# A change to a kernel

A Trainium2 kernel in Tile. Each change is traced through the code before it is run; then its result is given, and at the end why.

## The inputs

From the reference program:

~~~python
D_MODEL = 1024
BATCH = 1
SEQ = 1024
DEPTH = 1
DEC_BATCH = 8
DEC_SEQ = 1
PAST_LEN = 4096
PAGE_SIZE = 128
MIX_WIDTH = D_MODEL
MLA_HEADS = 8
MLA_HEAD_DIM = 64
ROPE_DIM = 32
KV_LORA = D_MODEL // 4
ATTN_WIDTH = MLA_HEADS * MLA_HEAD_DIM
CONV_CH = MIX_WIDTH - ATTN_WIDTH
CONV_K = 31
CONV_STATE = CONV_K - 1
MEM_TOKENS = 256
MEM_HEADS = 4
MEM_HEAD_DIM = D_MODEL // MEM_HEADS
D_FF = 4 * D_MODEL
Q_BLOCK = 128
ROPE_BASE = 10000.0
LN_EPS = 1e-5
ALPHA = (2.0 * DEPTH) ** 0.25
BETA = (8.0 * DEPTH) ** -0.25
Q_COLS = MLA_HEADS * (MLA_HEAD_DIM + ROPE_DIM)
IN_COLS = Q_COLS + KV_LORA + ROPE_DIM + 2 * CONV_CH
MLA_SCALE = (MLA_HEAD_DIM + ROPE_DIM) ** -0.5
MEM_SCALE = MEM_HEAD_DIM ** -0.5
kernel_name = 'hymba_mla_conformer_deepnorm_decoder_step'
_first_inputs = setup_inputs
_narrow_inputs = setup_inputs
~~~

The reference program's inputs, by name, type and shape:

~~~text
x_prompt: float32 [1, 1024, 1024]
x_sample: float32 [8, 1, 1024]
cache_ckv: float32 [1, 320, 128, 256]
cache_krope: float32 [1, 320, 128, 32]
state_conv: float32 [1, 8, 30, 512]
cache_mem_k: float32 [1, 8, 256, 4, 256]
cache_mem_v: float32 [1, 8, 256, 4, 256]
page_table: int32 [8, 32]
mem_prompt: float32 [1, 256, 1024]
w_in: float32 [1, 1024, 2080]
kv_norm_g: float32 [1, 256]
w_uk: float32 [1, 256, 8, 64]
w_uv: float32 [1, 256, 8, 64]
conv_w: float32 [1, 31, 512]
conv_b: float32 [1, 512]
conv_ln_g: float32 [1, 512]
conv_ln_b: float32 [1, 512]
w_o: float32 [1, 1024, 1024]
ln1_g: float32 [1, 1024]
ln1_b: float32 [1, 1024]
w_xq: float32 [1, 1024, 1024]
w_xk: float32 [1, 1024, 1024]
w_xv: float32 [1, 1024, 1024]
w_xo: float32 [1, 1024, 1024]
ln2_g: float32 [1, 1024]
ln2_b: float32 [1, 1024]
w_up: float32 [1, 1024, 4096]
w_down: float32 [1, 4096, 1024]
ln3_g: float32 [1, 1024]
ln3_b: float32 [1, 1024]
~~~

## The kernel

This version passes the check below. Parts that the changes do not touch are left out, as marked.

~~~python
from contextlib import ExitStack
import numpy as np
import concourse.bass as bass
import concourse.tile as tile
from concourse import bass_isa, mybir
from concourse._compat import with_exitstack
F32 = mybir.dt.float32
F32R = mybir.dt.float32r
BF16 = mybir.dt.bfloat16
I32 = mybir.dt.int32
AF = mybir.ActivationFunctionType
ALU = mybir.AluOpType
# ... lines 13 to 15 left out
P = 128
D = 1024
KD = D // P
S = 1024
NTL = S // P
DB = 8
NT = S + DB
CH = NT // 3
H = 8
HD = 64
RD = 32
QD = HD + RD
LAT = 256
CC = 512
NCT = CC // P
# ... lines 31 to 33 left out
MHD = 256
FF = 4096
NF = FF // P
# ... lines 37 to 51 left out
HT = NT // 2
TCH = ((0, 252), (252, HT))
NPAIR = NF // 2
KG = 2
NBLOCK = 2
# ... lines 57 to 96 left out
def decoder_step(ctx: ExitStack, tc: tile.TileContext, I: dict, O: dict):
    nc = tc.nc
    V, A, G, T = nc.vector, nc.scalar, nc.gpsimd, nc.tensor
    def pool(name, bufs=1, side="left", space=None):
# ... lines 101 to 105 left out
    class Banks:
# ... lines 107 to 109 left out
        def tile(self, shape, dtype, tag, name):
            b = self.of[tag].pop(0)
            self.of[tag].append(b)
            bank_order.remove(b)
            bank_order.append(b)
            return bank_pool.tile(shape, dtype, tag=f"bank{b}", bufs=1, name=name)
    def ff(ap):
        return ap.bitcast(F32)
    def cast(eng, dst, src):
        if eng == "a":
            return A.copy(dst, src)
        if eng == "v":
            return V.tensor_copy(dst, src)
        return G.tensor_scalar(dst, src, 1.0, 1.0, op0=ALU.mult, op1=ALU.mult)
    def lows(eng, dst, src, hi):
        return (V if eng == "v" else G).tensor_tensor(dst, src, ff(hi), op=ALU.subtract)
# ... lines 126 to 131 left out
    SP = 32
    def sample_rows(pool_, XH, XL):
        xs = pool_.tile([P, KD, SP + DB], F32R, name="xs")
        G.memset(ff(xs), 0.0)
        V.tensor_copy(xs[:, :, 0:DB], XH[:, :, S:NT])
        V.tensor_copy(xs[:, :, SP:], XL[:, :, S:NT])
        return xs
    def mm2(out, l, rh, rl, start, stop):
        T.matmul(out[:SP + DB], l, rh, start=start, stop=False)
        T.matmul(out[:SP + DB], l, rl, start=False, stop=stop)
    kp = ctx.enter_context(pool("const"))
    ident = kp.tile([P, P], F32, name="ident")
    nc.sync.dma_start(ident, I["k_ident"])
# ... lines 145 to 168 left out
    with ExitStack() as c1:
# ... lines 170 to 175 left out
        def to_T(src, rows, dh, dl, c0, he="a", le="v"):
# ... lines 177 to 189 left out
        utail, usn = mix[:CONV_S, 2, :CC], mix[SP:SP + DB, 2, :CC]
        wp = c1.enter_context(pool("w1", side="right"))
        WCOL = LAT + RD
        def load_w(cols, apart=False):
            parts, c = [], 0
            for a, n in cols:
                parts.append((c, a, n))
                c += n
            raws, hs_, ls_ = [], [], []
            for g in range(2):
                raws.append(wp.tile([P, 4, WCOL], F32, tag="raw", bufs=2, name="wraw"))
                hs_.append(wp.tile([P, 4, WCOL], F32R, tag="wh", bufs=4, name="wh"))
                ls_.append(wp.tile([P, 4, WCOL], F32R, tag="wl", bufs=4, name="wl"))
            for ps_ in [[p] for p in reversed(parts)] if apart else [parts]:
                for g in range(2):
                    for c, a, n in ps_:
                        nc.sync.dma_start(
                            raws[g][:, :, c:c + n],
                            I["w_in"][0, g * 512:(g + 1) * 512, a:a + n].rearrange("(k p) c -> p k c", p=P))
# ... lines 209 to 214 left out
        def load_x(tiles):
            for i in tiles:
                rows = P if i < NTL else DB
                xin = p0.tile([P, D], F32, tag="xin", bufs=4, name="xin")
                src = I["x_prompt"][0, i * P:(i + 1) * P, :] if i < NTL else I["x_sample"].rearrange("b t d -> (b t) d")
                nc.sync.dma_start(xin[:rows], src)
                to_T(xin, rows, XH, XL, i * P)
        def small_loads():
            for n, nm in enumerate(("conv_b", "conv_ln_g", "conv_ln_b")):
                nc.sync.dma_start(cvec[:, n, :], I[nm].rearrange("o (c p) -> p (o c)", p=P))
            nc.sync.dma_start(rope.rearrange("p a b c -> p (a b c)"), I["k_rope"])
            nc.sync.dma_start(kvg, I["kv_norm_g"].rearrange("o c -> (o c)").partition_broadcast(P))
            poff = p0.tile([P, 5], F32, name="poff")
            nc.sync.dma_start(poff, I["k_poff"])
            pexp = p0.tile([NPG, P], F32, name="pexp")
            nc.sync.dma_start(pexp, I["k_pexp"])
            pti = p0.tile([NPG, DB], I32, name="pti")
            nc.sync.dma_start(pti, I["page_table"].rearrange("b g -> g b"))
# ... lines 233 to 239 left out
            nc.sync.dma_start(cwn, I["conv_w"].rearrange("o k c -> (o k) c"))
# ... lines 241 to 244 left out
            stn = I["state_conv"].rearrange("o b k c -> (o b k) c")
# ... lines 246 to 262 left out
        for ct in range(NCT):
            wh, wl = w_next if ct == 0 else glu_w(ct)
            u = up.tile([P, CK - 1 + NT], F32, tag="u", bufs=4, name="u")
            us_.append(u)
            V.memset(u[:, 0:CK - 1], 0.0)
            for c in range(3):
# ... lines 269 to 273 left out
                for dst, w0 in ((pb, P), (pa, 0)):
                    for k in range(KD):
                        mm3(dst, wh(k, slice(w0, w0 + P)), wl(k, slice(w0, w0 + P)), XH[:, k, cols], XL[:, k, cols],
                            k == 0, k == KD - 1)
                sg = wp.tile([P, CH], F32, tag="tmp", bufs=2, name="sg")
# ... lines 279 to 291 left out
        nc.sync.dma_start(O["new_conv_s"][0, :, 0:CK - 2, :], I["state_conv"][0, :, 1:CK - 1, :])
# ... lines 293 to 306 left out
        xs = sample_rows(wp, XH, XL)
        wh, wl = load_w([(C0, LAT + RD)])
        for i in range(NTL + 1):
            rows, c0 = (P, i * P) if i < NTL else (DB, S)
            dst = cn[:, i, :] if i < NTL else cs
# ... lines 312 to 318 left out
            if i == NTL:
                ts = wp.tile([P, WCOL], F32, tag="tmp", bufs=2, name="ts")
                A.copy(ts[:DB], t[SP:SP + DB])
                V.tensor_tensor(ts[:DB], t[:DB], ts[:DB], op=ALU.add)
                t = ts
            sq = wp.tile([P, LAT], F32, tag="tmp", bufs=2, name="sq")
            ss = wp.tile([P, 1], F32, tag="ss", bufs=2, name="ss")
            A.activation(sq[:rows], t[:rows, 0:LAT], AF.Square, accum_out=ss[:rows])
            r = rstd_of(wp, ss[:rows], rows, 1.0 / LAT, "rs")
            A.copy(dst[:rows, LAT:], t[:rows, LAT:])
            V.scalar_tensor_tensor(dst[:rows, 0:LAT], t[:rows, 0:LAT], r[:rows], kvg[:rows], op0=ALU.mult, op1=ALU.mult)
            tmp = wp.tile([P, 1, RD], F32, tag="rt", bufs=2, name="rt")
            rotate(G, dst[:rows, None, LAT:], 1, tmp[:rows], rows, i)
            if i < NTL:
                nc.sync.dma_start(O["new_ckv_p"][0, 0, c0:c0 + P, :], dst[:, 0:LAT])
                nc.sync.dma_start(O["new_krope_p"][0, 0, c0:c0 + P, :], dst[:, LAT:])
            else:
                nc.sync.dma_start(O["new_ckv_s"][0, :, 0, :], dst[:, 0:LAT])
                nc.sync.dma_start(O["new_krope_s"][0, :, 0, :], dst[:, LAT:])
        for un in range(3):
            wh, wl = load_w([(un * 256, 256)])
            for i in range(NTL + 1):
                rows, c0 = (P, i * P) if i < NTL else (DB, S)
                dst = qn[:, i, :] if i < NTL else qs
# ... lines 343 to 350 left out
                A.copy(dst[:rows, cols], t[:rows] if i < NTL else t[SP:SP + DB])
                if i == NTL:
                    V.tensor_tensor(dst[:, cols], t[:DB], dst[:, cols], op=ALU.add)
                if un == 2:
                    tmp = wp.tile([P, H, RD], F32, tag="tmp", bufs=2, name="rtq")
                    rotate(V, dst[:rows].rearrange("p (h c) -> p h c", c=QD)[:, :, HD:], H, tmp[:rows], rows, i)
        for ct, u in enumerate(us_):
            cut = (512, 512, 256, 256)[ct]
            if cut:
                acc = mixC[:, ct, 0:cut]
                G.tensor_scalar(acc, u[:, 0:cut], convw[:, ct, 0:1], cvec[:, 0, ct:ct + 1], op0=ALU.mult, op1=ALU.add)
                for j in range(1, CK):
                    w = wp.tile([P, S // 2], F32, tag="tap", bufs=2, name="tap")
# ... lines 364 to 374 left out
        rows, c0 = (P, i * P) if i < NTL else (DB, S)
# ... lines 376 to 394 left out
    with ExitStack() as c3:
# ... lines 396 to 398 left out
        nc.sync.dma_start(mf, I["k_mask"])
        def lat_weights(nm):
            raw = ap_.tile([P, 2, H * HD], F32, tag="pr", bufs=5, name=nm + "raw")
            nc.sync.dma_start(raw, I[nm].rearrange("o (k p) h d -> p (o k) (h d)", p=P))
            wh = ap_.tile([P, 2, H * HD], F32R, name=nm + "h")
            wl = ap_.tile([P, 2, H * HD], F32R, name=nm + "l")
            split(wh, wl, raw, "p", "v")
# ... lines 406 to 430 left out
        def values(h4):
            v = ap_.tile([P, NTL, 4, 2, HD], F32R, tag="vhl", bufs=1, name="vhl")
            hc = slice(h4 * 4 * HD, (h4 + 1) * 4 * HD)
            for i in range(NTL):
                t = ps.tile([P, 4, HD], F32, tag="pv", name="tv")
                tf = t.rearrange("p a b -> p (a b)")
                for k in range(2):
                    ic = slice(i * P, (i + 1) * P)
                    mm3(tf, LH[:, k, ic], LL[:, k, ic], uvh[:, k, hc], uvl[:, k, hc], k == 0, k == 1)
                split(v[:, i, :, 0, :], v[:, i, :, 1, :], t)
            vhl[h4] = v
        def keys(h):
            for g in range(2):
                t = ps.tile([P, 512], F32, tag="pv", name="tk")
                cols = slice(g * 512, (g + 1) * 512)
                hc = slice(h * HD, (h + 2) * HD)
                for k in range(2):
                    mm3(t, ukh[:, k, hc], ukl[:, k, hc], LH[:, k, cols], LL[:, k, cols], k == 0, k == 1)
# ... lines 449 to 464 left out
        def scores(h, i):
# ... lines 466 to 473 left out
            for b in range(nbk):
# ... lines 475 to 482 left out
                scs.append((sc, n))
# ... lines 484 to 495 left out
        def weights(h, i):
# ... lines 497 to 520 left out
            if i % 4 == 3:
                o = os_.pop((h, g))
                dst = mixA[(h % 2) * HD:(h % 2 + 1) * HD, h // 2, g * 512:(g + 1) * 512]
                mla_end.append(A.copy(dst, o[HD:]))
                V.tensor_tensor(dst, o[:HD], dst, op=ALU.add)
# ... lines 526 to 554 left out
    with ExitStack() as c2:
# ... lines 556 to 562 left out
        ckv = I["cache_ckv"].rearrange("o n (s t) l -> (o n s) (t l)", t=8)
        krc = I["cache_krope"].rearrange("o n (s t) r -> (o n s) (t r)", t=32)
# ... lines 565 to 568 left out
        def gather_part(b, c):
            raw = (dp if b % 2 else ra).tile([P, 8, LAT], F32, tag="raw", bufs=4 + (b % 2 == 0), name="craw")
            G.indirect_dma_start(raw.rearrange("p t l -> p (t l)"), None, ckv,
                                 bass.IndirectOffsetOnAxis(ap=idx[:, b, c:c + 1], axis=0))
            raws.setdefault(b, []).append(raw)
# ... lines 574 to 577 left out
        nc.sync.dma_start(uk, I["w_uk"].rearrange("o (k p) h d -> p (o k) (h d)", p=P))
# ... lines 579 to 607 left out
        nc.sync.dma_start(summ, I["k_summ"])
# ... lines 609 to 723 left out
                on = dp.tile([P, 2, H], F32, tag="on", bufs=2, name="on")
# ... lines 725 to 730 left out
        def memory_in():
            for m in range(2):
                for g in range(2):
                    xin = pm.tile([P, 512], F32, tag="kwl", bufs=3, name="min")
                    nc.sync.dma_start(xin, I["mem_prompt"][0, m * P:(m + 1) * P, g * 512:(g + 1) * 512])
# ... lines 736 to 739 left out
        def memory_kv(h, wname, oname):
            acc = ps.tile([P, 2, MHD], F32, tag="mk", name="mk")
            for q in range(4):
                raw = pm.tile([P, 2, MHD], F32, tag="kwl", bufs=3, name="kraw")
                wh = pm.tile([P, 2, MHD], F32R, tag="kwh", bufs=2, name="kwh")
                nc.sync.dma_start(raw, I[wname][0, q * 256:(q + 1) * 256, h * MHD:(h + 1) * MHD]
                                  .rearrange("(k p) c -> p k c", p=P))
                wl = pm.tile([P, 2, MHD], F32R, tag="kwl", bufs=3, name="kwl")
                split(wh, wl, raw, "p", "v")
# ... lines 749 to 771 left out
        with tc.manual_schedule(engines={mybir.EngineType.PE}):
            for n in range(len(halves) + 3):
# ... lines 774 to 783 left out
                if n >= 3:
                    v = values(*halves[n - 3])
                    if next(v, ends) is not ends:
                        ends.append(v)
                if 1 <= n <= len(halves) and halves[n - 1][1]:
                    soft.append(softmax(halves[n - 1][0]))
# ... lines 790 to 800 left out
    spill = ctx.enter_context(tc.tile_pool(name="spill", bufs=1, space=DRAM))
    X1 = spill.tile([NT, D], F32, name="X1")
    X2 = spill.tile([NT, D], F32, name="X2")
# ... lines 804 to 809 left out
    def load_square(wp, nm, hp=None, **slot):
        out, last = [], {}
        whs = hp.tile([P, KD, D], F32R, name=f"{nm}h", **slot) if hp else None
        for k in range(KD):
            raw = wp.tile([P, D], F32, tag=f"l{k + 1}", name=f"{nm}r{k}")
            nc.sync.dma_start(raw, I[nm][0, k * P:(k + 1) * P, :])
            wh = whs[:, k] if hp else wp.tile([P, D], F32R, name=f"{nm}h{k}")
            wl = wp.tile([P, D], F32R, tag=f"l{k}", name=f"{nm}l{k}")
            last.update(split(wh, wl, raw, "pa"[k % 2], "v"))
            out.append((wh, wl))
# ... lines 820 to 825 left out
    def load_gb(pl, n):
        gb = pl.tile([P, 2, D], F32, name=f"gb{n}")
        for j, s in enumerate("gb"):
            nc.sync.dma_start(gb[:, j, :], I[f"ln{n}_{s}"].rearrange("o c -> (o c)").partition_broadcast(P))
        return gb
    def normalise(dst, src, mv, r, gb, rows, cols=slice(0, D)):
        V.scalar_tensor_tensor(dst, src, mv[:rows, 0:1], gb[:rows, 0, cols], op0=ALU.subtract, op1=ALU.mult)
        V.scalar_tensor_tensor(dst, dst, r[:rows], gb[:rows, 1, cols], op0=ALU.mult, op1=ALU.add)
# ... lines 834 to 846 left out
    def project_norm(ps, pl, wts, last, residual, gb, keep, order, npre, first, mid):
        def product(tiles):
# ... lines 849 to 853 left out
            for i in tiles:
                x = pl.tile([P, D], F32, tag="x", bufs=3, name="x")
                nc.sync.dma_start(x[:tile_cols(i)[0]], residual(i))
                rs.append(x)
                acc.append([ps.tile([P, 512], F32, tag="mm", name="po") for _ in range(2)])
# ... lines 859 to 868 left out
            for i, x, ts in zip(tiles, rs, acc):
                rows, _ = tile_cols(i)
                for n, t in enumerate(ts):
                    cols = slice(n * 512, (n + 1) * 512)
                    V.scalar_tensor_tensor(x[:rows, cols], x[:rows, cols], ALPHA, t[:rows], op0=ALU.mult, op1=ALU.add)
                    if i == NTL:
                        V.tensor_tensor(x[:rows, cols], x[:rows, cols], t[SP:SP + DB], op=ALU.add)
# ... lines 876 to 891 left out
    def x_in(i):
        return I["x_prompt"][0, i * P:(i + 1) * P, :] if i < NTL else I["x_sample"].rearrange("b t d -> (b t) d")
    with ExitStack() as c4:
        ps = Banks(mm=6, tr=2)
        wp = c4.enter_context(pool("wo", side="left"))
# ... lines 897 to 899 left out
        def sample_mix():
            uv = pl.tile([P, 2, H * HD], F32, tag="x", bufs=3, name="uvn")
            nc.sync.dma_start(uv, I["w_uv"].rearrange("o (k p) h d -> p (o k) (h d)", p=P))
# ... lines 903 to 914 left out
        with tc.issue_after(tail["pa"].ins), tc.issue_after(tail["pv"].ins):
            for i in range(3):
                split_mix(i)
            wts, last = load_square(wp, "w_o")
# ... lines 919 to 924 left out
        def load_xq(h):
            xp = xqs[h % 2]
            wh, wl = xp.tile([P, KD, 256], F32R, tag="wh", name="xwh"), []
            for g in range(2):
                ks = slice(NCT * g, NCT * g + NCT)
                raw = (xqs[1] if h else wp).tile([P, NCT, 256], F32, tag="raw" if h else "l8", name="xwr")
                nc.sync.dma_start(raw, I["w_xq"][0, g * 512:(g + 1) * 512, h * 256:(h + 1) * 256]
                                  .rearrange("(k p) c -> p k c", p=P))
                wl.append(xp.tile([P, NCT, 256], F32R, tag=f"l{g}", name="xwl"))
                split(wh[:, ks], wl[g], raw, "p", "v")
            return wh, wl
        xws = []
        project_norm(ps, pl, wts, last, x_in, gb, X1, ORD4, 3, None, lambda: (sample_mix(), xws.append(load_xq(0))))
# ... lines 938 to 967 left out
    with ExitStack() as c5:
        ps = Banks(mm=4, sq=1, qb=2, tr=1)
        ks = c5.enter_context(pool("ks", side="right"))
        xqs.append(c5.enter_context(pool("wxq2", side="right")))
        q2ab = mp.tile([P, 4, 2, NT], F32R, tag="m", name="q2ab")
        def sample_scores(h):
# ... lines 974 to 978 left out
            for g in range(4):
                kt = ks.tile([P, 2, 2, MHD], F32, tag="kt", bufs=3, name="kt")
                for j in range(2):
                    nc.sync.dma_start(kt[:, j], I["cache_mem_k"][0, 2 * g + j, :, h, :].rearrange("(m p) d -> p m d", p=P))
# ... lines 983 to 992 left out
        for h in range(MH):
            qh, qlo = (q2ab[:, 2 * h + j] if h < 2 else qx.tile([P, 2, NT], F32R, name=f"q2{j}{h}") for j in range(2))
            Q2.append((qh, qlo))
# ... lines 996 to 1013 left out
    with ExitStack() as c6:
# ... lines 1015 to 1043 left out
        def sample_values(b):
            if b == 0:
                acc.extend(ps.tile([64, 512], F32, tag="oa", name="oa") for _ in range(2))
            for m in range(2):
                w = pz[:, b, m].rearrange("p a h b -> p (a h b)")
                for n in range(2):
                    vr = pl.tile([P, 512], F32, tag="vsr", bufs=3, name="vsr")
                    nc.sync.dma_start(vr, I["cache_mem_v"][0, b, m * P:(m + 1) * P, 2 * n:2 * n + 2].rearrange("p h d -> p (h d)"))
                    vh = pl.tile([P, 512], F32R, tag="vsh", bufs=3, name="vsh")
                    vl = pl.tile([P, 512], F32R, tag="vsl", bufs=3, name="vsl")
                    split(vh, vl, vr, "p", "v")
                    T.matmul(acc[n], w, vh, start=(b == 0 and m == 0), stop=False)
                    T.matmul(acc[n], w, vl, start=False, stop=(b == DB - 1 and m == 1))
        for h in range(MH):
            kh, kl, vh, vl = kv
            qh, qlo = Q2[h]
            for g in range(2):
                pth = pl.tile([P, 2, 512], F32R, tag="pxh", bufs=2, name="pxh")
                ptl = pl.tile([P, 2, 512], F32R, tag="pxl", bufs=2, name="pxl")
                for ii in range(2):
                    sc = ps.tile([P, 2, MT], F32, tag="sc", name="scx")
                    for j in range(2):
                        i = 4 * g + 2 * ii + j
                        for e in range(2):
                            ic = slice(i * P, (i + 1) * P)
                            mm3(sc[:, j, :], qh[:, e, ic], qlo[:, e, ic], kh[:, e, :], kl[:, e, :], e == 0, e == 1)
                    nm = pl.tile([P, 2], F32, tag="nm", bufs=4, name="nmx")
                    V.reduce_max(nm, sc, axis=AX.X, negate=True)
                    pr = pl.tile([P, 2, MT], F32, tag="prx", bufs=3, name="prx")
                    sm = pl.tile([P, 2], F32, tag="smx", bufs=4, name="smx")
                    for j in range(2):
                        A.activation(pr[:, j, :], sc[:, j, :], AF.Exp, bias=nm[:, j:j + 1], scale=1.0, accum_out=sm[:, j:j + 1])
                    V.reciprocal(sm, sm)
                    for j in range(2):
                        G.tensor_scalar(pr[:, j, :], pr[:, j, :], sm[:, j:j + 1], 1.0, op0=ALU.mult, op1=ALU.mult)
                    t = ps.tile([P, 2, 2, P], F32, tag="tr", name="tpx")
                    for m in range(2):
                        for j in range(2):
                            T.transpose(t[:, m, j, :], pr[:, j, m * P:(m + 1) * P], ident)
                    tv = t.rearrange("p m j c -> p m (j c)")
                    cols = slice(ii * 256, (ii + 1) * 256)
                    split(pth[:, :, cols], ptl[:, :, cols], tv)
                for e in range(2):
                    o = ps.tile([P, 512], F32, tag="ov", name="ov")
                    for m in range(2):
                        ec = slice(e * P, (e + 1) * P)
                        mm3(o, vh[:, m, ec], vl[:, m, ec], pth[:, m, :], ptl[:, m, :], m == 0, m == 1)
                    split(XH[:, 2 * h + e, g * 512:(g + 1) * 512], XL[:, 2 * h + e, g * 512:(g + 1) * 512], o)
                if g == 0 and h + 1 < MH:
                    kv = load_kv(h + 1)
                if 2 * h + g == 1:
                    sample_softmax()
                elif 2 * h + g > 1:
                    sample_values(vb.pop(0))
        for b in vb:
            sample_values(b)
        oba = kp.tile([64, 768], F32, tag="qs", name="oba")
        obb = kp.tile([64, 256], F32, tag="cs", name="obb")
        A.copy(oba[:, 0:512], acc[0])
        A.copy(oba[:, 512:], acc[1][:, 0:256])
        A.copy(obb, acc[1][:, 256:])
        hxp.__exit__(None, None, None)
        sxp.__exit__(None, None, None)
        qxp.__exit__(None, None, None)
    with ExitStack() as c7:
        ps = Banks(mm=6, tr=2)
        wp = c7.enter_context(pool("wxo", side="left"))
        ufp = pool("wu", side="right")
        uf = ufp.__enter__()
        uwp = pool("wus", side="right")
        us2 = uwp.__enter__()
        pl = c7.enter_context(pool("p7", side="right"))
        wts, last = load_square(wp, "w_xo", mp, tag="m")
        gb = load_gb(pl, 2)
        def x1_of(i):
            rows, c0 = tile_cols(i)
            return X1[c0:c0 + rows, :]
        def sample_out():
            t = ps.tile([P, KD, 64], F32, tag="tr", name="tos")
            for k in range(KD):
                src = oba[:, k * P:(k + 1) * P] if k < 6 else obb[:, (k - 6) * P:(k - 5) * P]
                T.transpose(t[:, k, :], src, ident[:64, :64])
            os_ = pl.tile([P, KD, DB], F32, name="os")
            ol_ = pl.tile([P, KD, DB], F32, name="ol")
            for h in range(MH):
                ks = slice(2 * h, 2 * h + 2)
                A.copy(ol_[:, ks, :], t[:, ks, 32 + h * DB:32 + (h + 1) * DB])
                V.tensor_tensor(os_[:, ks, :], t[:, ks, h * DB:(h + 1) * DB], ol_[:, ks, :], op=ALU.add)
            split(XH[:, :, S:NT], XL[:, :, S:NT], os_, "v", "v")
        uraw, usum, uw = {}, {}, {}
# ... lines 1134 to 1150 stand in the diff
                    t = uf.tile([P, 4, P], F32, tag=f"s{n}", name=f"us{n}")
                    G.tensor_tensor(t, x, y, op=op)
                    usum[p, n] = t
                if q == 6:
                    summed(1, a21, a22, ALU.add)
                    summed(2, usum[p, 1], a11, ALU.subtract)
                elif q == 7:
                    summed(3, a11, a21, ALU.subtract)
                elif q == 3:
                    summed(4, a12, usum[p, 2], ALU.subtract)
                src = {1: a11, 2: a12, 4: a22, 11: a11, 12: a12, 21: a21, 22: a22}.get(q)
                if src is None:
                    src = usum[p, {3: 4, 5: 1, 6: 2, 7: 3}[q]]
                w = us2.tile([P, 2, 4, P], F32R, tag="w", bufs=4, name="uhl")
                split(w[:, 0], w[:, 1], src)
                uw[p, q] = w[:, 0], w[:, 1]
                yield
        upw = up_weights()
        project_norm(ps, pl, wts, last, x1_of, gb, X2, ORD7, 3, sample_out, lambda: [next(upw) for _ in range(4)])
    hc = {(q, g): spill.tile([P, KG, HT], F32, name=f"hc{q}{g}") for q in range(1, 8) for g in range(NPAIR // KG)}
    p8p = pool("p8")
    wp = p8p.__enter__()
    T1H, T1L = (wp.tile([P, 4, HT], F32R, name=n) for n in ("T1H", "T1L"))
    p8tp = pool("p8t")
    wt = p8tp.__enter__()
    for q in (6, 5, 1):
        for _ in range(2):
            wt.tile([P, HT], F32, tag=f"s{q}", bufs=2, name=f"s{q}")
    p8ep = pool("p8e", side="right")
    we = p8ep.__enter__()
    TT = mp.tile([P, 4, 4, HT], F32R, tag="m", name="TT")
    T2H, T2L, T3H, T3L = (TT[:, n] for n in range(4))
    up_, lo_ = slice(0, 4), slice(4, 8)
    def differences(a, b):
        w, q = b - a, slice(a - HT, b - HT)
        def whole(n, ks, cols):
            t = we.tile([P, 4, TCH[0][1]], F32, tag=f"d{n}", name=f"d{n}")[:, :, :w]
            if cols is not None:
                V.tensor_tensor(t, ff(XH[:, ks, cols]), ff(XL[:, ks, cols]), op=ALU.add)
            return t
        x11, x12, x22 = whole(0, up_, q), whole(1, up_, slice(a, b)), whole(2, lo_, slice(a, b))
        V.tensor_tensor(x11, x12, x11, op=ALU.subtract)
        t2 = whole(3, None, None)
        V.tensor_tensor(t2, x22, x11, op=ALU.subtract)
        split(T2H[:, :, q], T2L[:, :, q], t2)
        split(T1H[:, :, q], T1L[:, :, q], x11)
        V.tensor_tensor(x12, x22, x12, op=ALU.subtract)
        split(T3H[:, :, q], T3L[:, :, q], x12)
    def last_difference(a, b):
        w, q = b - a, slice(a - HT, b - HT)
        t = we.tile([P, 4, TCH[0][1]], F32, tag="d2", name="d2")[:, :, :w]
        V.tensor_tensor(t, ff(XH[:, lo_, q]), ff(XL[:, lo_, q]), op=ALU.add)
        V.tensor_tensor(t, t, ff(T2H[:, :, q]), op=ALU.subtract)
        V.tensor_tensor(t, t, ff(T2L[:, :, q]), op=ALU.subtract)
        split(XH[:, up_, a:b], XL[:, up_, a:b], t)
    first, second = slice(0, HT), slice(HT, NT)
    moving = {1: (XH[:, up_, first], XL[:, up_, first]), 2: (XH[:, lo_, first], XL[:, lo_, first]),
              3: (XH[:, lo_, second], XL[:, lo_, second]), 4: (XH[:, up_, second], XL[:, up_, second]),
              5: (T1H, T1L), 6: (T2H, T2L), 7: (T3H, T3L)}
    ps = Banks(a=4, b=2, c=2)
    acc, part, hh = {}, {}, {}
    def each(ts):
        return [(t[:, 0:b - a], slice(a, b)) for t, (a, b) in zip(ts, TCH)]
    def square(p, n, ts, other=None):
        x = wp.tile([P, HT], F32, tag="x", bufs=2, name="hx")
        h = wp.tile([P, HT], F32, tag=f"h{n}", name=f"h{n}")
        if other is None:
            for t, c in each(ts):
                A.activation(x[:, c], t, AF.Relu)
            V.tensor_tensor(h, x, x, op=ALU.mult)
        else:
            for t, c in each(ts):
                V.tensor_tensor(x[:, c], t, other[:, c], op=ALU.add)
            V.scalar_tensor_tensor(h, x, 0.0, x, op0=ALU.max, op1=ALU.mult)
# ... lines 1225 to 1231 stand in the diff
            out(m, t)
        if n == 11:
            out(2, hh[p, 11])
        elif n == 22:
            out(5, hh[p, 22])
            summed(1, 11, 22, ALU.add)
        elif n == 12:
            summed(3, 12, 22, ALU.subtract)
            summed(6, 11, 12, ALU.add)
        elif n == 21:
            summed(4, 21, 11, ALU.subtract)
            summed(7, 21, 22, ALU.add)
    def up(p, q):
        wh, wl = uw.pop((p, q))
        mh, ml = moving[q]
        bank = "abcacaa"[q - 1]
        if q in (1, 2, 5):
            acc[p, bank] = [ps.tile([P, 512], F32, tag=bank, name=f"u{bank}") for _ in TCH]
        ts = acc[p, bank]
        for t, (a, b) in zip(ts, TCH):
            for k in range(4):
                mm3(t[:, 0:b - a], wh[:, k, :], wl[:, k, :], mh[:, k, a:b], ml[:, k, a:b],
                    k == 0 and q in (1, 2, 5), k == 3, q in (6, 7, 3, 4))
        if q in (1, 5, 6):
            s_ = wt.tile([P, HT], F32, tag=f"s{q}", bufs=2, name=f"s{q}")
            for t, c in each(ts):
                A.copy(s_[:, c], t)
            part[p, q] = s_
        else:
            n = {2: 11, 7: 22, 3: 12, 4: 21}[q]
            square(p, n, ts, None if q == 4 else part.pop((p, {2: 1, 7: 5, 3: 6}[q])))
            outputs(p, n)
    def up_blocks(p):
        for j in range(2):
            for i in range(2):
                ts = [ps.tile([P, 512], F32, tag="bc"[i] if j else "a", name="ub") for _ in TCH]
                for t, (a, b) in zip(ts, TCH):
                    cols = slice(j * HT + a, j * HT + b)
                    for k in range(KD):
                        wh, wl = uw[p, 10 * (i + 1) + k // 4 + 1]
                        mm3(t[:, 0:b - a], wh[:, k % 4, :], wl[:, k % 4, :], XH[:, k, cols], XL[:, k, cols],
                            k == 0, k == KD - 1)
                square(p, 10 * (i + 1) + j + 1, ts)
                if j and p + 1 < NBLOCK:
# ... lines 1276 to 1282 stand in the diff
            if p == 0:
                for c0 in parts:
                    differences(*c0)
        for _ in range(3):
            next(upw)
# ... lines 1288 to 1293 stand in the diff
    p8tp.__exit__(None, None, None)
    p8p.__exit__(None, None, None)
    xtbp.__exit__(None, None, None)
    YT = mp.tile([P, KD, NT], F32, tag="m", name="YT")
    NGR = NPAIR // KG
    with ExitStack() as c9:
        sp2 = c9.enter_context(pool("st2", side="right"))
        a6p = c9.enter_context(pool("a6"))
        a6 = {}
        for nm in ("ah1", "al1", "bh1", "bl1", "br1", "br0", "bh0", "bl0", "ah0", "al0"):
            sp2.tile([P, KG, HT], F32 if nm[1] == "r" else F32R, tag=nm, name=nm[:2])
        turn = {}
# ... lines 1306 to 1313 stand in the diff
                              .rearrange("(k p) c -> p k c", p=P))
# ... lines 1315 to 1328 stand in the diff
            return hi, lo
        def squares(q, g, cols):
            w = cols[1] - cols[0]
            r = in_turn("br")[:, :, :w]
            nc.sync.dma_start(r, hc[q, g][:, :, cols[0]:cols[1]])
            hi, lo = in_turn("bh")[:, :, :w], in_turn("bl")[:, :, :w]
            split(hi, lo, r)
            return hi, lo
        GOES = {3: ((0, 1, 1), (1, 1, 1)), 5: ((0, 1, 1), (0, 0, -1)), 1: ((0, 0, 1), (1, 1, 1)), 2: ((1, 0, 1), (1, 1, -1)),
                4: ((0, 0, 1), (1, 0, 1)), 7: ((0, 0, 1),), 6: ((1, 1, 1),)}
        begun = set()
        def evict(q, m, t, a, b):
            src = t
            if len(GOES[q]) == 2 and a and q != 3:
                src = a6p.tile([P, HT // 2 + 6], F32, tag="ev", bufs=4, name="ev")[:, :b - a]
                A.copy(src, t)
            for i, j, sign in GOES[q]:
                y = YT[:, 4 * i + m, j * HT + a:j * HT + b]
                if (i, j, m, a) not in begun:
                    begun.add((i, j, m, a))
                    if q == 3 and i == 0:
                        V.tensor_copy(y, src)
                    else:
                        A.mul(y, src, float(sign))
                else:
                    V.tensor_tensor(y, y, src, op=ALU.add if sign > 0 else ALU.subtract)
        y2 = None
        def norm_of(i):
            rows, c0 = tile_cols(i)
            y = us2.tile([P, 2, 512], F32, tag="w", bufs=4, name="y")
            xr = y2.tile([P, 2, 512], F32, tag="xr", bufs=3, name="xr")
            nc.sync.dma_start(xr[:rows], X2[c0:c0 + rows, :].rearrange("r (g c) -> r g c", c=512))
            st = y2.tile([P, 8], F32, tag="st", bufs=3, name="nst")
            for g in range(2):
                t = ps.tile([P, 512], F32, tag="tr", name="ty")
                for k in range(4):
                    T.transpose(t[:rows, k * P:(k + 1) * P], YT[:, 4 * g + k, c0:c0 + rows], ident)
                V.scalar_tensor_tensor(y[:rows, g], xr[:rows, g], ALPHA, t[:rows], op0=ALU.mult, op1=ALU.add,
                                       accum_out=st[:rows, g:g + 1])
                if g == 0:
                    yield
            nm, r = st[:rows, 4:5], st[:rows, 5:6]
            V.tensor_tensor(nm, st[:rows, 0:1], st[:rows, 1:2], op=ALU.add)
            V.tensor_scalar(nm, nm, -1.0 / D, 0.0, op0=ALU.mult, op1=ALU.add)
            for g in range(2):
                A.activation(xr[:rows, g], y[:rows, g], AF.Square, bias=nm, scale=1.0, accum_out=st[:rows, 2 + g:3 + g])
            V.tensor_tensor(r, st[:rows, 2:3], st[:rows, 3:4], op=ALU.add)
            V.tensor_scalar(r, r, 1.0 / D, EPS, op0=ALU.mult, op1=ALU.add)
            G.tensor_tensor(r, r, mhalf[:rows], op=ALU.pow)
            dst = O["y_p"][0, c0:c0 + rows, :] if i < NTL else O["y_s"].rearrange("b t d -> (b t) d")
            for g in range(2):
                cols = slice(g * 512, (g + 1) * 512)
                V.scalar_tensor_tensor(xr[:rows, g], y[:rows, g], nm, gb3[:rows, 0, cols], op0=ALU.add, op1=ALU.mult)
# ... lines 1382 to 1388 stand in the diff
                    for t, a, b in ts[m]:
                        mc = slice(m * P, (m + 1) * P)
                        mm3(t[:, 0:b - a], ws[0][:, k, mc], ws[1][:, k, mc], bs[0][:, k, a:b], bs[1][:, k, a:b],
                            first_ and k == 0, last_ and k == KG - 1)
                yield m
        steps = [(q, g, None) for q in DNQ[:-1] for g in range(NGR)] + [(DNQ[-1], g, c) for c in (1, 0) for g in range(NGR)]
        ready = {}
        def prepare(n):
            if n < len(steps):
                q, g, c = steps[n]
                early = {3: g // 2 - 1 if g % 2 == 0 and g else None, 4: 3 + g if g < 5 else None}.get(q)
                ready[n] = a6.get(g) if q == 6 else weights(q, g), squares(q, g, (0, HT) if c is None else TCH[c])
                if early is not None:
# ... lines 1402 to 1415 stand in the diff
                           for a, b in (TCH if c is None else TCH[c:c + 1])] for m in range(4)]
                ws, bs = ready.pop(n)
                for m in product(ws, bs, [[x[:3] for x in r] for r in ts], g == 0, g == NGR - 1):
                    if g == NGR - 1:
                        for t, a, b, o in ts[m]:
                            evict(q, m, t[:, 0:b - a], o, o + b - a)
                if c is not None:
                    at = (1 - c) * NGR + g
                    while todo and todo[0][0] <= at:
                        for _ in todo.pop(0)[1]:
                            pass
                    if at == 2 * NGR - 2:
                        ends = [norm_of(4), norm_of(5)]
                        for x in ends:
                            next(x)
            for x in ends:
                next(x, None)
    uwp.__exit__(None, None, None)
    ufp.__exit__(None, None, None)
CONV_S = CK - 1
_INS = ["x_prompt", "x_sample", "cache_ckv", "cache_krope", "state_conv", "cache_mem_k", "cache_mem_v", "page_table",
        "mem_prompt", "w_in", "kv_norm_g", "w_uk", "w_uv", "conv_w", "conv_b", "conv_ln_g", "conv_ln_b", "w_o",
        "ln1_g", "ln1_b", "w_xq", "w_xk", "w_xv", "w_xo", "ln2_g", "ln2_b", "w_up", "w_down", "ln3_g", "ln3_b"]
_OUTS = [("y_p", (1, S, D)), ("y_s", (DB, 1, D)), ("new_ckv_p", (1, 1, S, LAT)), ("new_krope_p", (1, 1, S, RD)),
         ("new_conv_p", (1, 1, CK - 1, CC)), ("new_mem_k", (1, 1, MT, MH, MHD)), ("new_mem_v", (1, 1, MT, MH, MHD)),
         ("new_ckv_s", (1, DB, 1, LAT)), ("new_krope_s", (1, DB, 1, RD)), ("new_conv_s", (1, DB, CK - 1, CC))]
def kernel(**inputs):
    import concourse.bacc as bacc
    from concourse.bass_utils import run_bass_kernel_spmd
    nc = bacc.Bacc("TRN2", target_bir_lowering=False, num_devices=1)
    arrays, ins, outs = {}, {}, {}
    feed = {n: np.ascontiguousarray(inputs[n]) for n in _INS}
    feed.update(host_constants())
    for n, a in feed.items():
        arrays["in_" + n] = a
        ins[n] = nc.dram_tensor("in_" + n, a.shape, mybir.dt.from_np(a.dtype), kind="ExternalInput").ap()
    for n, shape in _OUTS:
        outs[n] = nc.dram_tensor("out_" + n, shape, F32, kind="ExternalOutput").ap()
    with tile.TileContext(nc, schedule_with_timeline_sim=True) as tc:
        decoder_step(tc, ins, outs)
    r = run_bass_kernel_spmd(nc, [arrays], core_ids=[0])
    return tuple(r.results[0]["out_" + n] for n, _ in _OUTS)
~~~

## The check

Each version is built for the chip and then run in the instruction-level simulator with its race detector on. The run must end, and the outputs must be finite and agree with the reference within bounds. A version can fail by a data race, a semaphore race, a deadlock, NaN or inf, wrong values, a read of memory that it has not written, or a refusal by the build. The simulator fills memory that was never written with NaN and refuses most reads of bytes that still belong to an earlier tile. Tile gives a tile its slot at its first write; tiles of one tag take their slots in the order in which the code first writes them, while other ready work may be reordered; a deadlock over slots is found when the kernel is built.

## Change 1, to the kernel above

~~~diff
--- before.py
+++ after.py
@@ -1134,17 +1134,19 @@
         n0 = NBLOCK
         usteps = [(n0, 1), (n0, 2), (n0 + 1, 1), (n0 + 1, 2)] + [(p, q) for p in (n0, n0 + 1) for q in UPQ[2:]] + \
             [(p, q) for p in range(n0 + 2, NPAIR) for q in UPQ]
-        def raw_tile(name):
-            return uf.tile([P, 2 * HT], F32, tag="raw", bufs=4, name=name)[:, :D]
+        def raw_tile(name, e):
+            return uf.tile([P, D], F32, tag=f"raw{e}", bufs=2, name=name)
+        def up_raw(p):
+            uraw[p] = []
+            for e in range(2):
+                r = raw_tile("uraw", e).rearrange("p (k c) -> p k c", c=P)
+                f = (p + e * NPAIR) * P
+                nc.sync.dma_start(r, I["w_up"][0, :, f:f + P].rearrange("(k p) c -> p k c", p=P))
+                uraw[p].append(r)
         def up_weights():
             for p, q in [(p, q) for p in range(NBLOCK) for q in (11, 12, 21, 22)] + usteps:
                 if p not in uraw:
-                    uraw[p] = []
-                    for e in range(2):
-                        r = raw_tile("uraw").rearrange("p (k c) -> p k c", c=P)
-                        f = (p + e * NPAIR) * P
-                        nc.sync.dma_start(r, I["w_up"][0, :, f:f + P].rearrange("(k p) c -> p k c", p=P))
-                        uraw[p].append(r)
+                    up_raw(p)
                 r1, r2 = uraw[p]
                 a11, a12, a21, a22 = r1[:, 0:4], r1[:, 4:8], r2[:, 0:4], r2[:, 4:8]
                 def summed(n, x, y, op):
@@ -1225,7 +1227,7 @@
         hh[p, n] = h
     def outputs(p, n):
         def out(m, h):
-            nc.sync.dma_start(hc[m, p // KG][:, p % KG, :], h)
+            (nc.gpsimd if p == NPAIR - 1 else nc.sync).dma_start(hc[m, p // KG][:, p % KG, :], h)
         def summed(m, x, y, op):
             t = wp.tile([P, HT], F32, tag="hs", bufs=3, name="hs")
             V.tensor_tensor(t, hh[p, x], hh[p, y], op=op)
@@ -1276,7 +1278,7 @@
                     next(upw), next(upw)
         for n in (11, 22, 12, 21):
             outputs(p, n)
-    with tc.manual_schedule(engines={mybir.EngineType.PE}):
+    with tc.manual_schedule(engines={mybir.EngineType.PE, mybir.EngineType.SP}):
         parts = ((HT, 6 * P), (6 * P, 7 * P), (7 * P, NT))
         for p in range(NBLOCK):
             up_blocks(p)
@@ -1288,6 +1290,8 @@
         for c0 in parts:
             last_difference(*c0)
         for p, q in usteps:
+            if q == 1 and NBLOCK + 2 <= p < NPAIR - 1:
+                up_raw(p + 1)
             next(upw, None)
             up(p, q)
     p8ep.__exit__(None, None, None)
@@ -1306,8 +1310,8 @@
         def in_turn(nm):
             turn[nm] = turn.get(nm, 1) ^ 1
             return sp2.tile([P, KG, HT], F32 if nm == "br" else F32R, tag=f"{nm}{turn[nm]}", name=nm)
-        def raw_block(i, j, g, other=False):
-            t = us2.tile([P, KG * 512], F32, tag="w", bufs=4, name="ar6") if other else raw_tile("ar")
+        def raw_block(i, j, g, other=0):
+            t = us2.tile([P, KG * 512], F32, tag="w", bufs=4, name="ar6") if other == 2 else raw_tile("ar", other)
             t = t.rearrange("p (k c) -> p k c", c=512)
             r0 = j * (FF // 2) + g * KG * P
             nc.sync.dma_start(t, I["w_down"][0, r0:r0 + KG * P, i * 512:(i + 1) * 512]
@@ -1315,14 +1319,14 @@
             return t
         def weights(q, g):
             if q == 6:
-                x, y = raw_block(1, 0, g, True), raw_block(0, 0, g, True)
+                x, y = raw_block(1, 0, g, 2), raw_block(0, 0, g, 2)
                 G.tensor_tensor(x, x, y, op=ALU.subtract)
                 hi, lo = (a6p.tile([P, KG, 512], F32R, name=f"a6{s_}{g}") for s_ in "hl")
             else:
                 i, j = {3: (0, 0), 5: (0, 1), 1: (1, 1), 2: (1, 0), 4: (1, 1), 7: (0, 1)}[q]
                 x = raw_block(i, j, g)
                 if q in (5, 1, 2, 7):
-                    y = raw_block(*((0, 0) if q in (5, 1) else (1, 1)), g)
+                    y = raw_block(*((0, 0) if q in (5, 1) else (1, 1)), g, 1)
                     V.tensor_tensor(x, x, y, op=ALU.subtract if q == 7 else ALU.add)
                 hi, lo = in_turn("ah")[:, :, :512], in_turn("al")[:, :, :512]
             split(hi, lo, x)
@@ -1382,7 +1386,7 @@
             for g in range(2):
                 cols = slice(g * 512, (g + 1) * 512)
                 V.scalar_tensor_tensor(y[:rows, g], xr[:rows, g], r, gb3[:rows, 1, cols], op0=ALU.mult, op1=ALU.add)
-                nc.sync.dma_start(dst[:, cols], y[:rows, g])
+                (nc.gpsimd if i not in (4, 5) else nc.sync).dma_start(dst[:, cols], y[:rows, g])
         def product(ws, bs, ts, first_, last_):
             for m in range(4):
                 for k in range(KG):
@@ -1402,14 +1406,14 @@
                     a6[early] = weights(6, early)
         ps = Banks(acc=8)
         prepare(0)
-        with tc.manual_schedule(engines={mybir.EngineType.PE}):
+        with tc.manual_schedule(engines={mybir.EngineType.PE, mybir.EngineType.SP}):
             for n, (q, g, c) in enumerate(steps):
                 if (q, g, c) == (2, 0, None):
                     y2 = c9.enter_context(pool("y2"))
                     gb3 = load_gb(y2, 3)
                 if (q, g, c) == (DNQ[-1], 0, 1):
                     ps = Banks(acc=4, tr=4)
-                    todo = [(2 * i + 1, norm_of(i)) for i in range(4)] + [(8 + 2 * i + 1, norm_of(6 + i)) for i in range(3)]
+                    todo = [(2 * i + 1, norm_of(i)) for i in range(4)] + [(n, norm_of(i)) for n, i in ((8, 6), (10, 7), (11, 8))]
                 prepare(n + 1)
                 if g == 0:
                     ts = [[(ps.tile([P, 512], F32, tag="acc", name="pd"), *((a, b) if c is None else (0, b - a)), a)
~~~

### Trace

1. The diff, in order.
- `raw_tile`: tag `raw` (4 slots of 2*HT, cut to D) becomes `raw0` and `raw1`, 2 slots each of D. `up_raw(p)` takes the two loads out of the generator.
- `outputs.out`: the `hc` store goes to the gpsimd queue for p = 15 and stays on sync otherwise.
- First `manual_schedule`: SP joins PE.
- The `usteps` loop: `up_raw(p + 1)` is called at q == 1 for 4 <= p < 15.
- `raw_block` and `weights`: `other` becomes 0, 1 or 2, choosing `raw0`, `raw1` or the `w` tag of `us2`.
- `norm_of`: y stores go to gpsimd except for i = 4, 5.
- Second `manual_schedule`: SP joins PE.
- `todo`: tiles 6, 7, 8 move from steps 9, 11, 13 to steps 8, 10, 11.

2. Raw tiles: shape and space. 2*HT = 1032 columns fall to 1024, and slots stay at 2 + 2 = 4, so space shrinks by 128 bytes per partition. `(k c)` with c = 128 gives k = 8 for `w_up`; with c = 512 it gives k = 2 = KG for `w_down`. Both fit, and this closes.

3. Raw tiles: do two slots per tag suffice when `up_raw` runs early? Index `usteps` from 0: (2,1), (2,2), (3,1), (3,2) are 0 to 3; the rest of pair 2 is 4 to 8, the rest of pair 3 is 9 to 13, and pair 4 starts at 14. Three `next(upw)` come before the loop, so at loop index n, before its own `next`, the generator has done indices through n + 2.
- Pair 4 is loaded by the generator at index 14, in the loop trip n = 11. It takes the slot of pair 2, last read at index 8.
- `up_raw(5)` runs at n = 14 and takes pair 3's slot, last read at index 13, already traced.
- `up_raw(6)` runs at n = 21 and takes pair 4's slot, last read at index 20, while the generator stands at 23.
- Pair 15 is loaded at p = 14.

`if p not in uraw:` prevents a second load. Every old reader precedes the new first write in the code, so the slots close here.

4. Stores of pair 15 on gpsimd. `h` and `hs` are F32 in SBUF and `hc` is an F32 DRAM tile, so no cast arises, and the path is SBUF to DRAM. `squares` reads `hc[q, g]` from the same spill tiles, so Tile sees the dependency. Legal and ordered.

5. SP in the first manual block. SP now issues its DMAs in code order, and a DMA that waits holds every later one on that queue. The question is whether a DMA early in that order needs something that only a later SP DMA frees.
The SP work here is raw loads and `out` stores. The tiles the stores read are `h = wp.tile([P, HT], F32, tag=f"h{n}", ...)`, from `p8p = pool("p8")`. The signature is `def pool(name, bufs=1, ...)` and the tile gives no `bufs`, so each of h11, h12, h21 and h22 has one slot. `hs` has `bufs=3`.

6. The block pairs 0 and 1. `up_blocks(p)` computes all four squares, then `for n in (11, 22, 12, 21): outputs(p, n)` follows. Pair 1's h11 waits on pair 0's outputs, all earlier in the code and on SP. No cycle is here.

7. The interleaved pairs 2 and 3. By `usteps`, the code runs:
- index 1, (2,2): `square(2, 11)` writes h11 of pair 2, then `out(2, hh[p, 11])` stores it.
- index 3, (3,2): `square(3, 11)` writes h11 of pair 3, then SP is given `out(2, hh[3, 11])`.
- indices 4 to 8: only now come pair 2's squares 22, 12 and 21 with their outputs.

The only h11 slot belongs to pair 2 until its last reader is done. Those readers include `summed(1, 11, 22, ...)`, `summed(6, 11, 12, ...)` and `summed(4, 21, 11, ...)` of pair 2, all later in the code than the write of pair 3's h11.
So the write of pair 3's h11 on VectorE must wait past them. Without manual order on SP this is possible: other ready vector work goes ahead, and stores of pair 2 may overtake the store of pair 3's h11.

8. The same place with SP in code order. Once the stores before index 3 have gone, the head of SP becomes the store of pair 3's h11. It cannot issue until that tile is written. All later `out` stores of pair 2 stand behind it.
Can pair 2 still finish its reads of h11? Each `summed` takes a new `hs`, freed only by its own `out(m, t)` on SP. The order of `UPQ` is left out, but `outputs` for 12 and for 21 read `hh[p, 22]`, so 22 comes first. Two orders remain:
- 22, 12, 21: the `hs` tiles are summed 1, 3, 6, 4, 7. The first three fill the three slots. The fourth, summed 4, reads h11 and needs a slot held by summed 1, whose store is behind the blocked head.
- 22, 21, 12: the tiles are summed 1, 4, 7, 3, 6. The first three fill the slots. The fifth, summed 6, reads h11 and lies behind the fourth, which has no slot.

Pairs 0 and 1 leave no help: their `hs` stores precede the head and free exactly these three slots. Tiles of one tag are first written in code order, so no `hs` can be skipped.

9. Does any other queue free an `hs` or skip the head? The gpsimd branch is taken only for `p == NPAIR - 1`, which is 15; pairs 2 and 3 use sync. The cycle is therefore: store of h11(3) on SP, write of h11(3), last read of h11(2) by a `summed`, an `hs` slot, the store of summed 1 on SP, the store of h11(3). Every edge follows from printed lines, given that manual order keeps SP in code order. PE is not needed for the cycle: pair 2's matmuls may run as far as their banks allow.

10. Down phase, raw blocks. `weights` writes x from `raw0` and y from `raw1`, and reads both inside the same call; for q = 6, both use `w`. `prepare(n + 1)` replaces the `ah`/`bh` turns of step n - 1, whose product is already traced. No fault.

11. `norm_of` and `todo`. NGR is 8. The first half of the last product (c = 1) evicts at step 7, before the `todo` test at step 8 runs tile 6, whose columns 768 to 895 lie in that half if the last product is 6; `DNQ` is left out. The list comprehension's `n` stays local, so `prepare(n + 1)` keeps the loop's n. The y stores on gpsimd are F32 SBUF to F32 DRAM. `xr` has three slots, and tiles 8, 4 and 5 fill them at step 14. Nothing new fails.

12. Weighing. Raw slots, shapes, queues and the later norm order hold. The fault met is the slot cycle at (3,2): one slot for h11 and three for `hs`, with all of their stores held in code order on SP. It does not depend on timing, and it is a cycle over slots, so the build should find it. The remaining doubt is how strictly the manual order binds DMAs on SP. Forecast: deadlock.

Verdict before the run: it deadlocks (chance of passing: 10 in 100).

### Result

The version deadlocked.

~~~text
DeadlockException: Deadlock detected!
Tile h11_12605 (needed by I-12608, InstTensorScalarPtr from kernel.py::1226) is waiting for a slot of tag 'h11' (without tag= or offset=, a tile's tag is its name) of pool 'p8' (bufs=1); all of that tag's slots are held by h11_12536.
Tile hs_12786 (needed by I-12787, InstTensorTensor from kernel.py::1233) is waiting for a slot of tag 'hs' (without tag= or offset=, a tile's tag is its name) of pool 'p8' (bufs=3); all of that tag's slots are held by hs_12711, hs_12746, hs_12749.
Tile h22_12888 (needed by I-12891, InstTensorScalarPtr from kernel.py::1226) is waiting for a slot of tag 'h22' (without tag= or offset=, a tile's tag is its name) of pool 'p8' (bufs=1); all of that tag's slots are held by h22_12706.
Tile hx_12923 (needed by I-12925, InstTensorTensor from kernel.py::1225) is waiting for a slot of tag 'x' of pool 'p8' (bufs=2); all of that tag's slots are held by hx_12604, hx_12887.
If the tiles on a line above must be live at the same time, raise bufs= for their tag or give some of them another tag.
  line 1458, in kernel: with tile.TileContext(nc, schedule_with_timeline_sim=True) as tc:
~~~

## Trying a fix

Step 9 found this cycle: `h11_12605` is pair 3's tile, `h11_12536` pair 2's; `hs_12786` waits for the slots of `hs_12711`, `hs_12746` and `hs_12749`. The `h22` and `x` lines are followers. Moving pair 3's `out(2, ...)` off SP breaks the cycle without more space.

~~~diff
--- before.py
+++ after.py
@@ -1228,5 +1228,5 @@
     def outputs(p, n):
         def out(m, h):
-            (nc.gpsimd if p == NPAIR - 1 else nc.sync).dma_start(hc[m, p // KG][:, p % KG, :], h)
+            (nc.gpsimd if p == NPAIR - 1 or (p, m) == (NBLOCK + 1, 2) else nc.sync).dma_start(hc[m, p // KG][:, p % KG, :], h)
         def summed(m, x, y, op):
             t = wp.tile([P, HT], F32, tag="hs", bufs=3, name="hs")
~~~

Pair 2's `hs` stores no longer stand behind pair 3's h11 store, so its sums can finish and free h11. Pool is outside the manual order, and the DRAM tile still orders the later read in `squares`. Later pairs run one after another, and no tile grows. The risk is a second cycle on SP, perhaps through a left-out line or in the down phase, that this one hid. Chance of passing: 85 in 100.

The patched version passed the check.

The run confirms that the `hc` store of pair 3's `h11` closed the slot cycle, and shows that no second fault in the check lay behind it; the patched version was not run on a chip. The patch cures the fault and adds no order. It gives up that one store's place in SP's code order. Four `hs` slots would also break the cycle, at a cost in space, but were not run.

## Why change 1 failed

The deciding rule comes from the code, where SP is made manual, and from the slot rule stated with the check: a store held in code order must not wait for a slot that only later stores on its queue can free. In the kernel before the change the same one-slot `h11` and three-slot `hs` lines stand; only PE was manual there, so pair 2's stores could go ahead.

On a chip. The build stops while the instructions are being ordered, so no program exists and nothing reaches a chip.

The trace in hindsight. Steps 7, 8 and 9 decided it, and they hold. Step 8 worked without `UPQ`, which is left out, by covering both orders after 22. The message points to the first, 22, 12, 21: `hx_12923`, the next `x` tile after that of pair 3's 22, is first written by the `InstTensorTensor` of line 1225, the branch with `other`, which 12 takes and 21 does not.

Step 3's indices also lean on `UPQ`, and step 11 on `DNQ`. The result settles step 12's doubt: the manual order does bind DMAs on SP. The patched version, which differs only in the queue of one store, bears out the closings of steps 3, 4, 10 and 11 as far as the check goes.

To carry over. When a DMA queue is added to `manual_schedule`, follow its DMAs in code order through any interleaved iterations. A DMA that waits for a tile whose slot is freed only after later DMAs on that queue is a deadlock, so count the slots of each tag live across the interleaving.
